# A change to a kernel

A Trainium2 kernel in raw Bass. Each change is traced through the code before it is run; then its result is given, and at the end why.

## The inputs

From the reference program:

~~~python
D_MODEL = 2048
BATCH = 1
SEQ = 256
DEPTH = 1
DEC_BATCH = 8
DEC_SEQ = 1
PAST_LEN = 2048
PAGE_SIZE = 128
MIX_WIDTH = D_MODEL
RW_WIDTH = MIX_WIDTH // 2
RW_HEAD = 64
RW_HEADS = RW_WIDTH // RW_HEAD
RW_LORA_W = 64
RW_LORA_A = 64
RW_LORA_G = 160
RW_COLS = 3 * RW_WIDTH + RW_LORA_W + RW_LORA_A + RW_LORA_G
RW_SPLITS = (RW_WIDTH, 2 * RW_WIDTH, 3 * RW_WIDTH, 3 * RW_WIDTH + RW_LORA_W, 3 * RW_WIDTH + RW_LORA_W + RW_LORA_A)
RW_LNX_EPS = 64e-5
NSA_WIDTH = MIX_WIDTH - RW_WIDTH
NSA_DK = 64
NSA_HEADS = NSA_WIDTH // NSA_DK
NSA_KV_HEADS = 4
NSA_GROUP = NSA_HEADS // NSA_KV_HEADS
NSA_KV = NSA_KV_HEADS * NSA_DK
CMP_STRIDE = 16
CMP_BLOCK = 2 * CMP_STRIDE
CMP_HID = 128
SLC_BLOCK = 64
SLC_RATIO = SLC_BLOCK // CMP_STRIDE
N_SEL = 16
WINDOW = 512
NSA_QBLK = 64
NSA_SPLITS = tuple(NSA_WIDTH + i * NSA_KV for i in range(7))
NSA_COLS = NSA_WIDTH + 6 * NSA_KV + 3 * NSA_HEADS
IN_COLS = RW_COLS + NSA_COLS
MEM_TOKENS = 256
X_HEADS = 4
X_HEAD_DIM = 128
~~~

The reference program's inputs, by name, type and shape:

~~~text
x_prompt: float32 [1, 256, 2048]
x_sample: float32 [8, 1, 2048]
mem_prompt: float32 [1, 256, 2048]
state_rwkv_shift: float32 [8, 3360]
state_rwkv_wkv: float32 [8, 16, 64, 64]
cache_cmp_k: float32 [160, 128, 4, 64]
cache_cmp_v: float32 [160, 128, 4, 64]
cache_slc_k: float32 [160, 128, 4, 64]
cache_slc_v: float32 [160, 128, 4, 64]
cache_win_k: float32 [8, 512, 4, 64]
cache_win_v: float32 [8, 512, 4, 64]
cache_mem_k: float32 [8, 256, 4, 128]
cache_mem_v: float32 [8, 256, 4, 128]
page_table: int32 [8, 16]
norm_mix_g: float32 [2048]
w_in: float32 [2048, 5968]
rw_mu: float32 [3360]
rw_w0: float32 [1024]
rw_w2: float32 [64, 1024]
rw_a0: float32 [1024]
rw_a2: float32 [64, 1024]
rw_g2: float32 [160, 1024]
rw_k_k: float32 [1024]
rw_k_a: float32 [1024]
rw_r_k: float32 [16, 64]
rw_lnx_g: float32 [1024]
rw_lnx_b: float32 [1024]
cmp_w1: float32 [2, 32, 64, 128]
cmp_b1: float32 [2, 128]
cmp_w2: float32 [2, 128, 64]
nsa_norm_g: float32 [1024]
w_out: float32 [2048, 2048]
norm_x_g: float32 [2048]
mem_norm_g: float32 [2048]
xq: float32 [2048, 512]
xk: float32 [2048, 512]
xv: float32 [2048, 512]
xo: float32 [512, 2048]
norm_ffn_g: float32 [2048]
peer_wq: float32 [2048, 2048]
peer_sub_keys: float32 [8, 2, 128, 128]
peer_u: float32 [16384, 2048]
peer_v: float32 [16384, 2048]
norm_f_g: float32 [2048]
~~~

## The kernel

This version passes the check below. Parts that the changes do not touch are left out, as marked.

~~~python
from contextlib import ExitStack
import numpy as np
import concourse.bass as bass
from concourse import mybir
ALU = mybir.AluOpType
ACT = mybir.ActivationFunctionType
AX = mybir.AxisListType.X
F32 = mybir.dt.float32
U32 = mybir.dt.uint32
I32 = mybir.dt.int32
BF16 = mybir.dt.bfloat16
ds = bass.DynSlice
P = 128
D = 2048
KC = D // P
TP, TS = 256, 8
T = TP + TS
RWC = 27
C_R, C_K, C_V, C_WA, C_G = 0, 8, 16, 24, 25
C_Q, C_KC, C_VC, C_KS, C_VS, C_KW, C_VW, C_GL = 27, 35, 37, 39, 41, 43, 45, 47
NCH = 48
CH = 32
NB = TP // CH
NCB = TP // 16 - 1
N_PHYS = 160
PG = 16
NCS = 127
NBLK = 33
RING = 4
# ... lines 30 to 50 left out
    def put(name, v, rows=P):
# ... lines 52 to 81 left out
        def sb(st, name, shape, dt=F32):
            names[0] += 1
            return st.enter_context(nc.sbuf_tensor(f"{name}_{names[0]}", shape, dt))
        def sem(name):
            names[0] += 1
            return top.enter_context(nc.semaphore(f"{name}_{names[0]}"))
        ps = top.enter_context(nc.psum_tensor("ps", [P, 8, 512], F32))
        con = sb(top, "con", [P, NCON])
        vec = sb(top, "vec", [P, NVEC])
        def cst(name, rows=P):
            a, n = CON[name]
            return con[0:rows, a:a + n]
# ... lines 94 to 96 left out
        ident, ones, bones = cst("ident"), cst("ones"), cst("bones")
        dve_step, act_step, pool_step = sem("dve_step"), sem("act_step"), sem("pool_step")
        steps = {"dve": 0, "act": 0, "pool": 0}
        def link(eng, ins):
            steps["dve"] += 1
            ins.then_inc(dve_step, 1)
            eng.wait_ge(dve_step, steps["dve"])
# ... lines 104 to 222 left out
        g.sb = sb
        g.sem = sem
        g.ps = ps
        g.cst = cst
        g.vcol = vcol
        g.ident = ident
        g.ones = ones
        g.bones = bones
        g.link = link
# ... lines 232 to 253 left out
                uT = sb(s3, "uT", [P, NCH, T])
# ... lines 255 to 270 left out
            wv = sb(st, "wv", [P, KC, 512])
# ... lines 272 to 294 left out
    nc, d, ps = g.nc, g.d, g.ps
# ... lines 296 to 324 left out
    nc, ps = g.nc, g.ps
# ... lines 326 to 339 left out
def rwkv(g, uT, cat):
    nc, d, ps, sb, sem, link, alink = g.nc, g.d, g.ps, g.sb, g.sem, g.link, g.alink
    ident, vcol, cst = g.ident, g.vcol, g.cst
    g.loads([(d["o_shift"], uT[:, 0:RWC, TP - 1:T])])
    with ExitStack() as st:
# ... lines 345 to 349 left out
        with ExitStack() as s1:
# ... lines 351 to 358 left out
            with nc.Block() as block:
# ... lines 360 to 379 left out
                def _(act):
# ... lines 381 to 384 left out
                    for m in range(8):
# ... lines 386 to 388 left out
                        act.activation(gg[:, m, :], ps[:, 3 * (m % 2) + 2, 0:T], ACT.Copy).then_inc(s_sig, 1)
# ... lines 390 to 460 left out
def rwkv_prompt(g, uT, kp, b_, sg, tmp, rt, y):
    nc, d, ps, sb, sem, link, alink = g.nc, g.d, g.ps, g.sb, g.sem, g.link, g.alink
    ident, cst = g.ident, g.cst
    r, kk, v = uT[:, 0:8, 0:TP], uT[:, 8:16, 0:TP], uT[:, 16:24, :]
    bt, kt = b_[:, :, 0:TP], kp[:, :, 0:TP]
    with ExitStack() as st:
        pc = sb(st, "pc", [P, NB, 8])
        state = sb(st, "state", [P, NB + 1, 8, 64])
# ... lines 469 to 471 left out
        with nc.Block() as block:
            @block.vector
            def _(dve):
# ... lines 475 to 484 left out
                dve.tensor_tensor(kt, e, kt, ALU.mult).then_inc(s_x, 1)
# ... lines 486 to 489 left out
            def _(act):
                act.wait_ge(s_cum, 1)
                act.activation(e, cum, ACT.Exp, scale=DECAY).then_inc(s_e, 1)
                act.wait_ge(s_x, 1)
                act.activation(e, cum, ACT.Exp, scale=-DECAY).then_inc(s_e, 1)
                act.wait_ge(s_x, 2)
                act.activation(e, t2, ACT.Exp, scale=DECAY).then_inc(s_e, 1)
# ... lines 497 to 499 left out
        with nc.Block() as block:
# ... lines 501 to 512 left out
            def _(dve):
                for m in range(8):
                    dve.wait_ge(s_mm, m + 1)
                    dve.tensor_tensor(y[:, m, 0:TP], ps[:, m % 4, 0:TP], y[:, m, 0:TP], ALU.add).then_inc(s_used, 1)
        g.loads([(d["o_pwkv"], state[:, NB, :, :])])
def rwkv_tile(g, tile, uT, bt, kt, v, pc, state, qT, y, spare):
    nc, ps, sb, sem, link = g.nc, g.ps, g.sb, g.sem, g.link
    ident, cst = g.ident, g.cst
    tok = slice(tile * P, (tile + 1) * P)
    tri = cst("tri")
    with ExitStack() as st:
        rows4 = sb(st, "rows4", [P, 4, 8, P])
        w = sb(st, "w", [P, 16, P])
        at = sb(st, "at", [P, 4, 8, 64])
        s_tr, s_cp = sem("rows_turned"), sem("rows_copied")
        with nc.Block() as block:
            @block.tensor
            def _(pe):
                for m in range(8):
                    if m >= 4:
                        pe.wait_ge(s_cp, m - 3)
                    for n, src in enumerate((uT[:, 8 + m, tok], bt[:, m, tok], kt[:, m, tok], v[:, m, tok])):
                        mm = pe.transpose(ps[:, m % 4, n * P:(n + 1) * P], src, ident)
                    mm.then_inc(s_tr, 1)
            @block.vector
            def _(dve):
                for m in range(8):
                    dve.wait_ge(s_tr, m + 1)
                    dve.tensor_copy(rows4[:, :, m, :], ps[:, m % 4, :].rearrange("p (n c) -> p n c", n=4)
                                    ).then_inc(s_cp, 1)
# ... lines 543 to 555 left out
        with nc.Block() as block:
            @block.tensor
            def _(pe):
                def step(n, grp, B, b0):
                    heads = heads_of(grp)
                    if n == 0:
                        for i, (m, h) in enumerate(heads):
                            rows = slice(64 * h, 64 * h + 64)
                            arm = uT[rows, m:m + 9:8, tok]
                            half = slice(256 * (i % 2), 256 * (i % 2) + 256)
# ... lines 566 to 603 left out
                    else:
                        for i, (m, h) in enumerate(heads):
                            rows = slice(64 * h, 64 * h + 64)
                            for c in range(4):
                                tk = slice(CH * c, CH * c + CH)
# ... lines 609 to 621 left out
            def _(dve):
                def answer(n, grp, B, b0, count):
                    def wide(x):
                        return x.rearrange("p i t -> p (i t)")
                    if n == 0:
                        strict = tri[:, 0:P].unsqueeze(1).broadcast_to([P, 2, P])
                        incl = tri[:, P:2 * P].unsqueeze(1).broadcast_to([P, 2, P])
                        for i2 in range(2):
# ... lines 630 to 635 left out
                            last = dve.tensor_tensor(B["rk"][:, 0, two, :], bankk[:, :, 0, :], incl, ALU.mult)
                    elif n == 1:
# ... lines 638 to 641 left out
                        last = dve.tensor_copy(wide(B["nv"][:, 0, :, :]), ps[:, b0 + 1, 0:256])
                    elif n < 10:
                        q = (n - 2) // 2
                        a, b = q % 2, (q + 1) % 2
                        if n % 2 == 0:
                            if q < 3:
                                dve.tensor_copy(wide(B["xs"][:, b, :, :]), ps[:, b0 + 1, :])
                            last = dve.tensor_copy(wide(B["ms"][:, b, :, :]), ps[:, b0, :])
                        else:
                            dve.wait_ge(s_v, count - 1)
                            last = dve.tensor_tensor(wide(B["rs"][:, b, :, :]), ps[:, b0 + 2, :],
                                                     wide(B["rs"][:, a, :, :]), ALU.add)
                    elif n == 10:
                        last = dve.tensor_copy(wide(w[:, 4 * grp:4 * grp + 4, :]), ps[:, b0 + 3, :])
                    elif n == 11:
                        m2 = slice(2 * grp, 2 * grp + 2)
                        dve.tensor_tensor(qT[:, m2, tok], ps[:, b0, 0:256].rearrange("p (m t) -> p m t", m=2),
                                          uT[:, m2, tok], ALU.add)
                        last = dve.tensor_copy(y[:, m2, tok], ps[:, b0 + 1, 0:256].rearrange("p (m t) -> p m t", m=2))
                    else:
                        m2 = slice(2 * grp, 2 * grp + 2)
                        for h in range(2):
                            rows = slice(64 * h, 64 * h + 64)
                            eye = ident[rows, rows].unsqueeze(1).broadcast_to([64, 2, 64])
                            for c in range(4):
                                last = dve.tensor_tensor(at[rows, c, m2, :], ps[rows, b0 + c, 0:P].rearrange(
                                    "p (m j) -> p m j", m=2), eye, ALU.add)
                    last.then_inc(s_v, 1)
                count = 0
                for two in range(2):
                    for n in range(STEPS):
                        for k in range(2):
                            dve.wait_ge(s_pe, count + 1)
                            answer(n, 2 * two + k, bufs[k], 4 * k, count)
                            count += 1
        s_st, s_ev = sem("state_mm"), sem("state_new")
# ... lines 678 to 705 stand in the diff
    ident = g.ident
    with ExitStack() as st:
        S = sb(st, "S", [P, 64, 64])
        big = sb(st, "big", [P, 64, 64])
        vs = sb(st, "vs", [P, 6, 64])
        packed = sb(st, "packed", [P, 6, TS, 8])
        sa = sb(st, "sa", [P, 64])
        yr = sb(st, "yr", [P, 64])
        s_in, s_pk, s_tr, s_cp, s_y, s_yt, s_out = (sem(n) for n in (
            "st_in", "packed", "turned", "rows", "y_rows", "y_turned", "st_out"))
        with nc.Block() as block:
            @block.sync
            def _(sp):
                sp.dma_start(S[:, :, :].rearrange("p i j -> p (i j)"), d["wkv"]).then_inc(s_in, 16)
                sp.wait_ge(s_y, 1)
                sp.dma_start(d["o_swkv"], S[:, :, :].rearrange("p i j -> p (i j)")).then_inc(s_out, 16)
                sp.wait_ge(s_out, 16)
            @block.tensor
            def _(pe):
# ... lines 725 to 731 left out
                mm.then_inc(s_tr, 1)
# ... lines 733 to 738 left out
            def _(dve):
# ... lines 740 to 743 left out
                dve.wait_ge(s_tr, 1)
                dve.tensor_copy(vs[:, :, :].rearrange("p n c -> p (n c)"), ps[:, 0, 0:384]).then_inc(s_cp, 1)
                dve.wait_ge(s_cp, 2)
# ... lines 747 to 759 left out
                dve.tensor_reduce(yr[:, :], big[:, :, :], AX, ALU.add).then_inc(s_y, 1)
# ... lines 761 to 764 left out
            def _(act):
                act.wait_ge(s_cp, 1)
                act.activation(vs[:, 5, :], vs[:, 5, :], ACT.Exp, scale=DECAY).then_inc(s_cp, 1)
def nsa_prompt(g, uT, cat):
    nc, d, ps, sb, sem, link = g.nc, g.d, g.ps, g.sb, g.sem, g.link
    ident, cst, vcol = g.ident, g.cst, g.vcol
    with ExitStack() as st:
        vnat = sb(st, "vnat", [P, 2, 2, 256])
        gates = sb(st, "gates", [P, 2, 48])
        kcb = sb(st, "kcb", [P, 2, NCB])
        vcb = sb(st, "vcb", [NCB, 4, 64])
        with ExitStack() as s1:
# ... lines 777 to 779 left out
            s_in, s_sg, s_mm, s_cp, s_h = (sem(n) for n in ("np_in", "np_gates", "np_mm", "np_copied", "np_hid"))
            with nc.Block() as block:
# ... lines 782 to 819 left out
                def _(act):
                    act.activation(uT[0:48, C_GL, :], uT[0:48, C_GL, :], ACT.Sigmoid).then_inc(s_sg, 1)
                    for kv in range(2):
                        act.wait_ge(s_mm, 4 + kv)
                        for h in range(2):
                            act.activation(hid[:, kv, h, :, :],
                                           ps[:, 3 + 2 * kv + h, 0:2 * NCB].rearrange("p (a c) -> p a c", a=2),
                                           ACT.Gelu_apprx_tanh, bias=vcol("b1", kv)).then_inc(s_h, 1)
                @block.vector
                def _(dve):
                    for n in range(2):
                        dve.wait_ge(s_mm, n + 1)
                        dve.tensor_copy(vnat[:, n, :, :].rearrange("p t c -> p (t c)"), ps[:, n, :])
                    dve.wait_ge(s_mm, 3)
                    dve.tensor_copy(gates[:, :, :].rearrange("p t c -> p (t c)"), ps[:, 2, 0:96])
                    dve.wait_ge(s_mm, 6)
# ... lines 836 to 843 stand in the diff
        s_pad, s_sc, s_m, s_nm, s_ex, s_p, s_tr, s_pt, s_pv, s_o = (sem(n) for n in (
            "padded", "scores", "masked", "maxima", "exps", "weights", "turned", "turned_copied", "products", "taken"))
        with nc.Block() as block:
            @block.tensor
            def _(pe):
# ... lines 849 to 867 stand in the diff
                    pair = u // 2
                    if h == 0 and pair >= 2:
                        pe.wait_ge(s_o, pair - 1)
                    kc = (2 * p + h) * 64
# ... lines 872 to 884 stand in the diff
                pv(N - 1)
            @block.vector
# ... lines 887 to 911 stand in the diff
                    dst = gates_p[:, t, :].rearrange("p (h n) -> p h n", n=3)
                    dve.tensor_copy(dst[:, :, 0:2], src[:, :, 1:3])
                    dve.tensor_scalar(dst[:, :, 2], src[:, :, 0], cst("cvalid")[:, t:t + 1], None, ALU.mult)
                link(dve, dve.memset(S[:, :, 2, :], NEG))
                for u in range(N + 1):
                    if u < N:
                        first(u)
                    if u >= 1:
                        second(u - 1)
# ... lines 921 to 937 stand in the diff
                    act.activation(cat[:, 8 + 4 * p + gq, t * P:(t + 1) * P], ps[:, 6 + pair % 2, 0:P],
                                   ACT.Copy).then_inc(s_o, 1)
                for u in range(N + 2):
                    if u < N:
                        exps(u)
                    if 1 <= u <= N:
                        copy(u - 1)
                    if u >= 3 and u % 2 == 1:
                        take((u - 3) // 2)
def nsa_sample(g, uT, cat):
    nc, d, ps, sb, sem, link, alink = g.nc, g.d, g.ps, g.sb, g.sem, g.link, g.alink
    ident, ones, cst, vcol = g.ident, g.ones, g.cst, g.vcol
    PW = 2 * P
    with ExitStack() as st:
        free = uT[:, 0:RWC, :].rearrange("p c t -> p (c t)")
        Q = free[:, 0:16 * P]
        vcb = sb(st, "vcb", [P, 8, 256])
# ... lines 955 to 986 left out
        with ExitStack() as s1:
# ... lines 988 to 998 left out
            with nc.Block() as block:
                @block.sync
                def _(sp):
                    sp.dma_start(w1[:, :, :, :], d["cmp_w1"]).then_inc(s_in, 16)
                    sp.dma_start(w2[:, :, :], d["cmp_w2"]).then_inc(s_in, 16)
                    for b in range(TS):
                        if b >= 2:
                            sp.wait_ge(s_done, b - 1)
                        with sp.Fori(0, PG) as j:
                            page = sp.value_load(ptab[0:1, ds(j + b * PG, 1)], min_val=0, max_val=N_PHYS - 1)
# ... lines 1009 to 1012 left out
                def _(pe):
                    pe.wait_ge(s_in, 32)
                    for b in range(TS):
                        pe.wait_ge(s_pg[b % 2], 16 * PG * (b // 2 + 1))
# ... lines 1017 to 1054 left out
                def _(act):
                    for m in range(2 * TS):
                        act.wait_ge(s_lh, 2 * m + 1)
                        act.activation(lo[:, :], ps[:, 5, :], ACT.Copy).then_inc(s_lo, 1)
                        act.wait_ge(s_hs, m + 1)
                        act.activation(hid[:, :, :], hs[:, :, :], ACT.Gelu_apprx_tanh, bias=vcol("b1", m % 2)
                                       ).then_inc(s_hid, 1)
                @block.vector
                def _(dve):
                    for m in range(2 * TS):
                        dve.wait_ge(s_lh, 2 * m + 2)
                        dve.wait_ge(s_lo, m + 1)
                        dve.tensor_tensor(hs[:, :, :], ps[:, 6, :].rearrange("p (k c) -> p k c", k=4)[:, :, 1:P],
                                          lo[:, :].rearrange("p (k c) -> p k c", k=4)[:, :, 0:NCS], ALU.add
                                          ).then_inc(s_hs, 1)
                        dve.wait_ge(s_cb, m + 1)
                        if m % 2 == 0:
                            if m >= 2:
                                dve.wait_ge(s_c, m // 2)
                            dve.tensor_copy(kcb[:, :, :], ps[:, 7, 0:256].rearrange("p (a c) -> p a c", a=2)[:, :, 0:NCS]
                                            ).then_inc(s_cbc, 1)
                        else:
# ... lines 1077 to 1088 stand in the diff
            with nc.Block() as block:
# ... lines 1090 to 1101 stand in the diff
                    dve.tensor_copy(wk[:, :, :, 0], uT[:, C_KW:C_KW + 2, TP:T].rearrange("p a b -> p b a")
                                    ).then_inc(s_new, 1)
                @block.tensor
                def _(pe):
                    pe.wait_ge(s_new, 1)
                    for b in range(TS):
                        for p in range(2):
                            pe.matmul(ps[:, 5, :], q_of(p, b), wk[:, b, p, :],
                                      start=(b == 0 and p == 0), stop=(b == TS - 1 and p == 1))
                            pe.matmul(ps[:, 6, 0:1], q_of(p, b), uT[:, C_KS + p, TP + b:TP + b + 1],
                                      start=(b == 0 and p == 0), stop=(b == TS - 1 and p == 1))
        A_W, A_C, A_N, A_E = 2048, 2560, 2560 + NCS, 2560 + P
        W = sb(st, "W", [P, A_E])
        pT = sb(st, "pT", [P, 21, P])
        nm, sm, gr = (sb(st, n, [P, 3]) for n in ("nm", "sm", "gr"))
        with ExitStack() as s1:
            imp = sb(s1, "imp", [32, 4 * NBLK + 4])
            ims = sb(s1, "ims", [32, NBLK])
            wk2 = sb(s1, "wk2", [32, NBLK])
# ... lines 1121 to 1123 left out
            with nc.Block() as block:
                @block.vector
                def _(dve):
                    link(dve, dve.tensor_copy(W[:, A_C:A_C + NCS], ps[:, 4, 0:NCS]))
                    link(dve, dve.tensor_reduce(nm[:, 0:1], W[:, A_C:A_C + NCS], AX, ALU.max))
                    dve.tensor_scalar(nm[:, 0:1], nm[:, 0:1], -0.125, None, ALU.mult).then_inc(s_v, 1)
# ... lines 1130 to 1159 left out
                    dve.tensor_scalar(nm[:, 1:3], nm[:, 1:3], -0.125, None, ALU.mult).then_inc(s_v, 1)
# ... lines 1161 to 1169 left out
                def _(act):
                    act.wait_ge(s_v, 1)
                    act.activation(W[:, A_C:A_N], W[:, A_C:A_N], ACT.Exp, scale=0.125, bias=nm[:, 0:1],
                                   accum_out=sm[:, 0:1]).then_inc(s_a, 1)
                    act.wait_ge(s_v, 4)
                    act.activation(W[:, 0:A_W], W[:, 0:A_W], ACT.Exp, scale=0.125, bias=nm[:, 1:2],
                                   accum_out=sm[:, 1:2])
                    act.activation(W[:, A_N:A_E], W[:, A_N:A_E], ACT.Exp, scale=0.125, bias=nm[:, 1:2])
                    act.activation(W[:, A_W:A_C], W[:, A_W:A_C], ACT.Exp, scale=0.125, bias=nm[:, 2:3],
                                   accum_out=sm[:, 2:3]).then_inc(s_a, 1)
                @block.tensor
                def _(pe):
                    pe.wait_ge(s_v, 2)
                    pe.matmul(ps[0:32, 7, 0:NCS], cst("gsum"), W[:, A_C:A_N], start=True, stop=True).then_inc(s_p, 1)
                    pe.wait_ge(s_v, 3)
                    pe.matmul(ps[:, 7, P:P + NBLK], cst("gexp", 32), wk2[:, :], start=True, stop=True).then_inc(s_p, 1)
        with ExitStack() as s1:
            wv = sb(s1, "wv", [P, TS, 4, PW])
            diag = sb(s1, "diag", [P, 2, P])
# ... lines 1189 to 1194 stand in the diff
                @block.sync
# ... lines 1196 to 1209 stand in the diff
                    for n in range(2):
                        pe.matmul(ps[:, 6, n * P:(n + 1) * P], ones, diag[:, n, :], start=True, stop=True)
                    for n in range(21):
                        if n % 4 == 0 and n >= 8:
                            pe.wait_ge(s_cp, n // 4 - 1)
                        w = P if n < 20 else NCS
                        mm = pe.transpose(ps[0:w, (n // 4) % 2, (n % 4) * P:(n % 4 + 1) * P], W[:, n * P:n * P + w], ident)
                        if n % 4 == 3 or n == 20:
# ... lines 1218 to 1236 stand in the diff
                    link(dve, dve.tensor_scalar(diag[:, 1, :], ident, W[:, A_W:A_W + 1], None, ALU.mult))
                    dve.memset(W[:, A_W:A_W + 1], 0.0).then_inc(s_d, 1)
                    for n in range(6):
# ... lines 1240 to 1256 stand in the diff
                            src = o[rows, 64 * p:64 * p + 64].rearrange("q (b k e) -> q k e b", b=8, k=2)[:, h]
                            dve.tensor_copy(cat[rows, 8 + 4 * p:12 + 4 * p, TP:T], src)
def cross(g, memk, memv, xT, ring):
    nc, d, ps, sb, sem, link = g.nc, g.d, g.ps, g.sb, g.sem, g.link
    ident, cst = g.ident, g.cst
    SC = float(P) ** -0.5
    with ExitStack() as st:
        qx = sb(st, "qx", [P, 4, T])
        ox = sb(st, "ox", [P, 4, T])
        wo = sb(st, "wo", [P, 4, D])
        ck = sb(st, "ck", [P, TS, 4, TP])
        cv = sb(st, "cv", [P, TS, 2, 512])
# ... lines 1269 to 1279 left out
        S = sb(st, "S", [P, 9, TP])
        pT = sb(st, "pT", [P, 9, 2, P])
        mx, nm, sm, rs = (sb(st, n, [P, 9]) for n in ("mx", "nm", "sm", "rs"))
        s_q, s_sc, s_nm, s_ex, s_p, s_tr, s_cp, s_pv, s_o = (sem(n) for n in (
            "x_q", "x_scores", "x_max", "x_exp", "x_weights", "x_turned", "x_copied", "x_products", "x_taken"))
        with nc.Block() as block:
            @block.tensor
            def _(pe):
# ... lines 1288 to 1297 left out
                for u in range(9):
                    r = P if u < 8 else 32
                    pe.wait_ge(s_p, u + 1)
                    if u >= 2:
                        pe.wait_ge(s_cp, u - 1)
                    for m in range(2):
                        mm = pe.transpose(ps[:, 5 + u % 2, m * P:m * P + r], S[0:r, u, m * P:(m + 1) * P], ident[0:r, 0:r])
                    mm.then_inc(s_tr, 1)
                for u in range(8):
                    h = u // 2
                    pe.wait_ge(s_cp, u + 1)
                    if u >= 4:
                        pe.wait_ge(s_o, u - 3)
# ... lines 1311 to 1313 left out
                    mm.then_inc(s_pv, 1)
                pe.wait_ge(s_cp, 9)
# ... lines 1316 to 1320 left out
                mm.then_inc(s_pv, 1)
            @block.vector
            def _(dve):
# ... lines 1324 to 1326 left out
                for u in range(9):
# ... lines 1328 to 1331 left out
                    dve.tensor_scalar(nm[0:r, u:u + 1], mx[0:r, u:u + 1], -SC, None, ALU.mult).then_inc(s_nm, 1)
                for u in range(9):
# ... lines 1334 to 1336 left out
                    dve.tensor_scalar(S[0:r, u, :], S[0:r, u, :], rs[0:r, u:u + 1], None, ALU.mult).then_inc(s_p, 1)
                for u in range(9):
                    r = P if u < 8 else 32
                    dve.wait_ge(s_tr, u + 1)
                    dve.tensor_copy(pT[:, u, :, 0:r], ps[:, 5 + u % 2, 0:TP].rearrange("p (m t) -> p m t", m=2)[:, :, 0:r]
                                    ).then_inc(s_cp, 1)
                for u in range(8):
                    dve.wait_ge(s_pv, u + 1)
                    dve.tensor_copy(ox[:, u // 2, (u % 2) * P:(u % 2 + 1) * P], ps[:, u % 4, 0:P]).then_inc(s_o, 1)
                dve.wait_ge(s_pv, 9)
# ... lines 1347 to 1349 left out
            def _(act):
                for u in range(9):
                    r = P if u < 8 else 32
                    act.wait_ge(s_nm, min(2 * (u // 2) + 2, 9))
                    act.activation(S[0:r, u, :], ps[0:r, u // 2, (u % 2) * TP:(u % 2 + 1) * TP], ACT.Exp, scale=SC,
                                   bias=nm[0:r, u:u + 1], accum_out=sm[0:r, u:u + 1]).then_inc(s_ex, 1)
        s_mm, s_add = sem("xo_products"), sem("xo_added")
        with nc.Block() as block:
# ... lines 1358 to 1367 left out
            def _(dve):
                for m in range(KC):
                    dve.wait_ge(s_mm, m + 1)
                    dve.tensor_tensor(xT[:, m, :], ps[:, m % 4, 0:T], xT[:, m, :], ALU.add).then_inc(s_add, 1)
def peer(g, xT, ring):
    nc, d, ps, sb, sem, link = g.nc, g.d, g.ps, g.sb, g.sem, g.link
    s_keys, s_res = g.sem("keys_in"), g.sem("residual_out")
    with ExitStack() as st:
        jT, gT = (sb(st, n, [P, T]) for n in ("jT", "gT"))
        rows = sb(st, "rows", [P, T], U32)
        chosen_i = sb(st, "chosen_i", [P, 3, P], BF16)
        H = sb(st, "H", [P, 2, T, P // 2])
# ... lines 1380 to 1394 left out
def activate(g, hf, H, q, keys, spare, s_keys, jT, gT, rows, chosen_i, ring):
    nc, d, ps, sb, sem, link = g.nc, g.d, g.ps, g.sb, g.sem, g.link
    ident, cst = g.ident, g.cst
    landed, used, drained = g.landed, g.used, g.drained
    r0, N = g.rounds[0], P // RING
    g.rounds[0] += N
    LOW = -3e38
    PER = 4
    assert 3 * PER * RING <= P // 2
    with ExitStack() as st:
# ... lines 1405 to 1420 left out
        s_mm, s_cp, s_v, s_e, s_r, s_tr, s_ct = (sem(n) for n in (
            "key_scores", "scores_copied", "shifted", "exps", "choices", "choices_turned", "choices_copied"))
        parts = [(0, P), (P, P), (TP, TS)]
        with nc.Block() as block:
# ... lines 1425 to 1433 left out
            def _(pe):
# ... lines 1435 to 1444 left out
                for t, (a, n) in enumerate(parts):
# ... lines 1446 to 1455 left out
                    mm.then_inc(s_tr, 1)
                rounds(3 * PER, N)
            @block.scalar
            def _(act):
                def rounds(a, b, half=0):
                    with act.Fori(a, b) as i:
                        for k in range(RING):
                            act.wait_ge(used[k], i + (r0 + 1))
                            to = H[:, half, :, ds(i * RING + (k - half * (P // 2)), 1)].rearrange("p t j -> p (t j)")
                            act.activation(to, ps[:, k, 0:T], ACT.Gelu_apprx_tanh).then_inc(drained[k], 1)
                for t, (a, n) in enumerate(parts):
# ... lines 1467 to 1469 left out
                    for c in range(4):
                        ins = act.activation(s[0:n, 4 * c:4 * c + 4, :].rearrange("p a k -> p (a k)"), ps[0:n, 4 + c, :],
                                             ACT.Copy)
                    ins.then_inc(s_cp, 1)
                    rounds(PER * t, PER * t + PER - 1)
                    act.wait_ge(s_v, t + 1)
                    act.activation(res[0:n, 2, :], res[0:n, 2, :], ACT.Exp).then_inc(s_e, 1)
# ... lines 1477 to 1481 left out
            def _(dve):
                def top16(n, x, y, vals, idx, count):
                    for c in range(count):
                        last = dve.max(vals[0:n, c, 0:8], x[0:n, c, :])
                    link(dve, last)
                    for c in range(count):
                        dve.max_index(idx[0:n, c, 0:8], vals[0:n, c, 0:8], x[0:n, c, :])
                        last = dve.match_replace(y[0:n, c, :], vals[0:n, c, 0:8], x[0:n, c, :], LOW)
                    link(dve, last)
                    for c in range(count):
                        last = dve.max(vals[0:n, c, 8:16], y[0:n, c, :])
                    link(dve, last)
                    for c in range(count):
                        last = dve.max_index(idx[0:n, c, 8:16], vals[0:n, c, 8:16], y[0:n, c, :])
                    link(dve, last)
                for t, (a, n) in enumerate(parts):
                    dve.wait_ge(s_cp, t + 1)
# ... lines 1499 to 1506 left out
                    dve.tensor_tensor(res[0:n, 2, :].rearrange("p (h k) -> p h k", k=16), cv[0:n, :, :],
                                      cv[0:n, :, 0:1].broadcast_to([n, 8, 16]), ALU.subtract).then_inc(s_v, 1)
# ... lines 1509 to 1524 left out
                    dve.tensor_tensor(ex, ex, z[0:n, :].unsqueeze(2).broadcast_to([n, 8, 16]), ALU.mult).then_inc(s_r, 1)
                    dve.wait_ge(s_tr, t + 1)
# ... lines 1527 to 1538 left out
def combine(g, jT, gT, rows, chosen_i, H, xT, ring):
    nc, d, ps, sb, sem, link = g.nc, g.d, g.ps, g.sb, g.sem, g.link
    cst = g.cst
# ... lines 1542 to 1546 left out
    F = [low[:, KC * T:KC * T + D], high[:, 0:D], high[:, D:2 * D]]
# ... lines 1548 to 1555 left out
    N = len(groups)
# ... lines 1557 to 1706 left out
    wide = np.zeros((D, NCH * P), w.dtype)
# ... lines 1708 to 1770 left out
~~~

## The check

Each version is built for the chip and then run in the instruction-level simulator with its race detector on. The run must end, and the outputs must be finite and agree with the reference within bounds. A version can fail by a data race, a semaphore race, a deadlock, NaN or inf, wrong values, a read of memory that it has not written, or a refusal by the build. The simulator fills memory that was never written with NaN and refuses most reads of bytes that still belong to an earlier tile. The race detector takes semaphore waits and drains, with what follows from them, as order. Queue order serves between TensorE's matmuls and transposes, except in the row-tile case below; on another engine it does not order a compute instruction's write after an earlier compute instruction's read, whatever the distance. It also counts as data races, when nothing orders them, two engines on one PSUM bank and 32-partition quadrant, reads included; two matmuls from different row tiles of one tiling mode into one bank and quadrant; and two Pool instructions in which different Q7 cores both read or both write the same 16 partitions, the cores being counted from each operand's start partition. A wait on an engine's compute instruction covers its earlier compute instructions. Most reads of SBUF or PSUM bytes last written under another tensor's name are refused, padding included.

## Change 1, to the kernel above

~~~diff
--- before.py
+++ after.py
@@ -678,28 +678,35 @@
         with nc.Block() as block:
             @block.tensor
             def _(pe):
+                for m in range(8):
+                    for h in range(2):
+                        rows = slice(64 * h, 64 * h + 64)
+                        for c in range(4):
+                            tk = slice(CH * c, CH * c + CH)
+                            pe.matmul(ps[rows, c, m * 64:m * 64 + 64], rows4[tk, 1, m, 64 * h:64 * h + 64],
+                                      w[tk, 4 * (m // 2) + 2 * h + m % 2, 64:P], start=(m == 0), stop=False,
+                                      tile_position=(CH * c, 64 * h), skip_group_check=True)
+                        for c in range(4):
+                            tk = slice(CH * c, CH * c + CH)
+                            pe.matmul(ps[rows, c, m * 64:m * 64 + 64], rows4[tk, 2, m, 64 * h:64 * h + 64],
+                                      rows4[tk, 3, m, 64 * h:64 * h + 64], start=False, stop=False,
+                                      tile_position=(CH * c, 64 * h), skip_group_check=True)
                 for c in range(4):
-                    tk = slice(CH * c, CH * c + CH)
                     if c >= 1:
                         pe.wait_ge(s_ev, c)
                     for m in range(8):
                         for h in range(2):
                             rows = slice(64 * h, 64 * h + 64)
-                            out = ps[rows, c % 2, m * 64:m * 64 + 64]
-                            pos = (CH * c, 64 * h)
-                            pe.matmul(out, rows4[tk, 1, m, 64 * h:64 * h + 64], w[tk, 4 * (m // 2) + 2 * h + m % 2, 64:P],
-                                      start=True, stop=False, tile_position=pos)
-                            pe.matmul(out, rows4[tk, 2, m, 64 * h:64 * h + 64], rows4[tk, 3, m, 64 * h:64 * h + 64],
-                                      start=False, stop=False, tile_position=pos)
-                            mm = pe.matmul(out, at[rows, c, m, :], state[rows, 4 * tile + c, m, :],
-                                           start=False, stop=True)
+                            mm = pe.matmul(ps[rows, c, m * 64:m * 64 + 64], at[rows, c, m, :],
+                                           state[rows, 4 * tile + c, m, :], start=False, stop=(m == 7),
+                                           skip_group_check=True)
                     mm.then_inc(s_st, 1)
             @block.vector
             def _(dve):
                 for c in range(4):
                     dve.wait_ge(s_st, c + 1)
                     n = 4 * tile + c
-                    dve.tensor_tensor(state[:, n + 1, :, :], ps[:, c % 2, :].rearrange("p (m j) -> p m j", m=8),
+                    dve.tensor_tensor(state[:, n + 1, :, :], ps[:, c, :].rearrange("p (m j) -> p m j", m=8),
                                       pc[:, n, :].unsqueeze(2).broadcast_to([P, 8, 64]), ALU.mult).then_inc(s_ev, 1)
 def rwkv_sample(g, r, v, kk, kp, b_, sg, y):
     nc, d, ps, sb, sem, link = g.nc, g.d, g.ps, g.sb, g.sem, g.link
@@ -836,8 +843,8 @@
                     dve.tensor_copy(kcb[:, :, :].rearrange("p a c -> p (a c)"), ps[:, 7, 0:2 * NCB])
                     dve.tensor_copy(vcb[:, :, :].rearrange("p a c -> p (a c)"), ps[0:NCB, 7, 64:320])
         gates_p = sb(st, "gates_p", [P, 2, 48])
-        S = sb(st, "S", [P, 2, 3, TP])
-        mx, nm, sm, gr = (sb(st, n, [P, 2, 3]) for n in ("mx", "nm", "sm", "gr"))
+        S = sb(st, "S", [P, 3, 3, TP])
+        mx, nm, sm, gr = (sb(st, n, [P, 3, 3]) for n in ("mx", "nm", "sm", "gr"))
         pT = sb(st, "pT", [P, 2, 5, P])
         units = [(p, gq, t, h) for p in range(2) for gq in range(4) for t in range(2) for h in range(2)]
         N = len(units)
@@ -849,19 +856,23 @@
                 def scores(u):
                     p, gq, t, h = units[u]
                     rows = slice(64 * h, 64 * h + 64)
+                    w = (t + 1) * P
                     q = uT[rows, C_Q + 4 * p + gq, t * P:(t + 1) * P]
                     if u >= 2:
                         pe.wait_ge(s_m, u - 1)
-                    pe.matmul(ps[:, h, 0:TP], q, uT[rows, C_KS + p, 0:TP], start=True, stop=True)
-                    pe.matmul(ps[:, h, TP:2 * TP], q, uT[rows, C_KW + p, 0:TP], start=True, stop=True)
+                    pe.matmul(ps[:, h, 0:w], q, uT[rows, C_KS + p, 0:w], start=True, stop=True)
+                    pe.matmul(ps[:, h, TP:TP + w], q, uT[rows, C_KW + p, 0:w], start=True, stop=True)
                     pe.matmul(ps[:, 2 + h, 0:NCB], q, kcb[rows, p, :], start=True, stop=True).then_inc(s_sc, 1)
                 def turn(u):
+                    t = units[u][2]
                     pe.wait_ge(s_p, u + 1)
-                    if u >= 1:
-                        pe.wait_ge(s_pt, u)
-                    for n in range(4):
-                        pe.transpose(ps[:, 4, n * P:(n + 1) * P], S[:, u % 2, n // 2, (n % 2) * P:(n % 2 + 1) * P], ident)
-                    pe.transpose(ps[0:NCB, 5, 0:P], S[:, u % 2, 2, 0:NCB], ident).then_inc(s_tr, 1)
+                    if u >= 2:
+                        pe.wait_ge(s_pt, u - 1)
+                    for n in range(2):
+                        for kt in range(t + 1):
+                            k = n * (t + 1) + kt
+                            pe.transpose(ps[:, 4 + u % 2, k * P:(k + 1) * P], S[:, u % 3, n, kt * P:(kt + 1) * P], ident)
+                    pe.transpose(ps[0:NCB, 2 + u % 2, P:2 * P], S[:, u % 3, 2, 0:NCB], ident).then_inc(s_tr, 1)
                 def pv(u):
                     p, gq, t, h = units[u]
                     pe.wait_ge(s_pt, u + 1)
@@ -872,13 +883,14 @@
                     out = ps[64 * h:64 * h + 64, 6 + pair % 2, 0:P]
                     for n in range(2):
                         for kt in range(t + 1):
-                            pe.matmul(out, vnat[:, n, kt, kc:kc + 64], pT[:, u % 2, 2 * n + kt, :],
+                            pe.matmul(out, vnat[:, n, kt, kc:kc + 64], pT[:, u % 2, n * (t + 1) + kt, :],
                                       start=(n == 0 and kt == 0), stop=False)
                     pe.matmul(out, vcb[:, 2 * p + h, :], pT[0:NCB, u % 2, 4, :], start=False, stop=True).then_inc(s_pv, 1)
                 scores(0)
+                scores(1)
                 for u in range(N):
-                    if u + 1 < N:
-                        scores(u + 1)
+                    if u + 2 < N:
+                        scores(u + 2)
                     turn(u)
                     if u >= 1:
                         pv(u - 1)
@@ -887,25 +899,28 @@
             def _(dve):
                 def first(u):
                     p, gq, t, h = units[u]
+                    w = (t + 1) * P
                     dve.wait_ge(s_sc, u + 1)
-                    if u >= 2:
-                        dve.wait_ge(s_tr, u - 1)
-                    mask = cst("causal")[:, t * TP:(t + 1) * TP].unsqueeze(1).broadcast_to([P, 2, TP])
-                    dve.tensor_tensor(S[:, u % 2, 0:2, :], ps[:, h, :].rearrange("p (a k) -> p a k", a=2), mask, ALU.add)
-                    dve.tensor_tensor(S[:, u % 2, 2, 0:NCB], ps[:, 2 + h, 0:NCB],
+                    if u >= 3:
+                        dve.wait_ge(s_tr, u - 2)
+                    mask = cst("causal")[:, t * TP:t * TP + w].unsqueeze(1).broadcast_to([P, 2, w])
+                    dve.tensor_tensor(S[:, u % 3, 0:2, 0:w], ps[:, h, :].rearrange("p (a k) -> p a k", a=2)[:, :, 0:w], mask,
+                                      ALU.add)
+                    dve.tensor_tensor(S[:, u % 3, 2, 0:NCB], ps[:, 2 + h, 0:NCB],
                                       cst("cmask")[:, t * NCB:(t + 1) * NCB], ALU.add).then_inc(s_m, 1)
                     dve.wait_ge(s_m, u + 1)
-                    link(dve, dve.tensor_reduce(mx[:, u % 2, :], S[:, u % 2, :, :], AX, ALU.max))
-                    dve.tensor_scalar(nm[:, u % 2, :], mx[:, u % 2, :], -0.125, None, ALU.mult).then_inc(s_nm, 1)
+                    link(dve, dve.tensor_reduce(mx[:, u % 3, :], S[:, u % 3, :, 0:w], AX, ALU.max))
+                    dve.tensor_scalar(nm[:, u % 3, :], mx[:, u % 3, :], -0.125, None, ALU.mult).then_inc(s_nm, 1)
                 def second(u):
                     p, gq, t, h = units[u]
+                    w = (t + 1) * P
                     a = ((2 * p + h) * 4 + gq) * 3
                     dve.wait_ge(s_ex, u + 1)
-                    link(dve, dve.reciprocal(gr[:, u % 2, :], sm[:, u % 2, :]))
-                    link(dve, dve.tensor_tensor(gr[:, u % 2, :], gr[:, u % 2, :], gates_p[:, t, a:a + 3], ALU.mult))
-                    dve.tensor_scalar(S[:, u % 2, 2, 0:NCB], S[:, u % 2, 2, 0:NCB], gr[:, u % 2, 2:3], None, ALU.mult)
-                    dve.tensor_tensor(S[:, u % 2, 0:2, :], S[:, u % 2, 0:2, :],
-                                      gr[:, u % 2, 0:2].unsqueeze(2).broadcast_to([P, 2, TP]), ALU.mult
+                    link(dve, dve.reciprocal(gr[:, u % 3, :], sm[:, u % 3, :]))
+                    link(dve, dve.tensor_tensor(gr[:, u % 3, :], gr[:, u % 3, :], gates_p[:, t, a:a + 3], ALU.mult))
+                    dve.tensor_scalar(S[:, u % 3, 2, 0:NCB], S[:, u % 3, 2, 0:NCB], gr[:, u % 3, 2:3], None, ALU.mult)
+                    dve.tensor_tensor(S[:, u % 3, 0:2, 0:w], S[:, u % 3, 0:2, 0:w],
+                                      gr[:, u % 3, 0:2].unsqueeze(2).broadcast_to([P, 2, w]), ALU.mult
                                       ).then_inc(s_p, 1)
                 for t in range(2):
                     src = gates[:, t, :].rearrange("p (h n) -> p h n", n=3)
@@ -921,17 +936,20 @@
             @block.scalar
             def _(act):
                 def exps(u):
+                    w = (units[u][2] + 1) * P
                     act.wait_ge(s_nm, u + 1)
-                    for n, w in enumerate((TP, TP, NCB)):
-                        ins = act.activation(S[:, u % 2, n, 0:w], S[:, u % 2, n, 0:w], ACT.Exp, scale=0.125,
-                                             bias=nm[:, u % 2, n:n + 1], accum_out=sm[:, u % 2, n:n + 1])
+                    for n, k in enumerate((w, w, NCB)):
+                        ins = act.activation(S[:, u % 3, n, 0:k], S[:, u % 3, n, 0:k], ACT.Exp, scale=0.125,
+                                             bias=nm[:, u % 3, n:n + 1], accum_out=sm[:, u % 3, n:n + 1])
                     ins.then_inc(s_ex, 1)
                 def copy(u):
+                    k = 2 * (units[u][2] + 1)
                     act.wait_ge(s_tr, u + 1)
                     if u >= 2:
                         act.wait_ge(s_pv, u - 1)
-                    act.activation(pT[:, u % 2, 0:4, :].rearrange("p n t -> p (n t)"), ps[:, 4, :], ACT.Copy)
-                    act.activation(pT[0:NCB, u % 2, 4, :], ps[0:NCB, 5, 0:P], ACT.Copy).then_inc(s_pt, 1)
+                    act.activation(pT[:, u % 2, 0:k, :].rearrange("p n t -> p (n t)"), ps[:, 4 + u % 2, 0:k * P], ACT.Copy)
+                    act.activation(pT[0:NCB, u % 2, 4, :], ps[0:NCB, 2 + u % 2, P:2 * P], ACT.Copy
+                                   ).then_inc(s_pt, 1)
                 def take(pair):
                     p, gq, t, _ = units[2 * pair]
                     act.wait_ge(s_pv, 2 * pair + 2)
@@ -1077,12 +1095,12 @@
                             dve.tensor_copy(vcb[0:NCS, m // 2, :], ps[0:NCS, 7, 256:512]).then_inc(s_cbc, 1)
         VS = 4
         vpages = sb(st, "vpages", [P, VS, PG, PW])
-        s_vp = [sem(f"vpages{k}") for k in range(VS)]
-        def value_pages(eng, b):
-            with eng.Fori(0, PG) as j:
+        s_vp = [[sem(f"vpages{k}_{m}") for m in range(4)] for k in range(VS)]
+        def value_pages(eng, b, m):
+            with eng.Fori(4 * m, 4 * m + 4) as j:
                 page = eng.value_load(ptab[0:1, ds(j + b * PG, 1)], min_val=0, max_val=N_PHYS - 1)
                 eng.dma_start(vpages[:, b % VS, ds(j, 1), :],
-                              d["slc_v"][ds(page, 1), :, :].rearrange("a p n -> p a n")).then_inc(s_vp[b % VS], 16)
+                              d["slc_v"][ds(page, 1), :, :].rearrange("a p n -> p a n")).then_inc(s_vp[b % VS][m], 16)
         with ExitStack() as s1:
             wk = sb(s1, "wk", [P, TS, 2, 512])
             s_in, s_new, s_w = sem("window_in"), sem("window_new"), sem("window_scores")
@@ -1090,12 +1108,14 @@
                 @block.sync
                 def _(sp):
                     sp.dma_start(wk[:, :, :, :], d["win_k"]).then_inc(s_in, 16)
-                    value_pages(sp, 0)
-                    value_pages(sp, 2)
+                    for m in range(4):
+                        value_pages(sp, 0, m)
+                        value_pages(sp, 2, m)
                 @block.scalar
                 def _(act):
-                    value_pages(act, 1)
-                    value_pages(act, 3)
+                    for m in range(4):
+                        value_pages(act, 1, m)
+                        value_pages(act, 3, m)
                 @block.vector
                 def _(dve):
                     dve.wait_ge(s_in, 16)
@@ -1189,6 +1209,7 @@
             o = sb(s1, "o", [P, P])
             t = sb(s1, "t", [P, P])
             t2 = sb(s1, "t2", [P, P])
+            wide = sb(s1, "wide", [P, 512])
             s_in, s_d, s_tr, s_cp, s_pv, s_o, s_z = (sem(n) for n in (
                 "wv_in", "diag_made", "w_turned", "w_copied", "pv_done", "o_copied", "zeroed"))
             with nc.Block() as block:
@@ -1196,14 +1217,16 @@
                 def _(sp):
                     sp.dma_start(wv[:, :, :, :], d["win_v"]).then_inc(s_in, 16)
                     sp.wait_ge(g.stored, g.n_stored[0])
-                    for b in range(VS, TS, 2):
-                        sp.wait_ge(s_pv, b - VS + 1)
-                        value_pages(sp, b)
+                    for m in range(4):
+                        sp.wait_ge(s_pv, m + 1)
+                        value_pages(sp, VS, m)
+                        value_pages(sp, VS + 2, m)
                 @block.scalar
                 def _(act):
-                    for b in range(VS + 1, TS, 2):
-                        act.wait_ge(s_pv, b - VS + 1)
-                        value_pages(act, b)
+                    for m in range(4):
+                        act.wait_ge(s_pv, m + 1)
+                        value_pages(act, VS + 1, m)
+                        value_pages(act, VS + 3, m)
                 @block.tensor
                 def _(pe):
                     pe.wait_ge(s_d, 1)
@@ -1218,19 +1241,30 @@
                             mm.then_inc(s_tr, 1)
                     pe.wait_ge(s_cp, 6)
                     pe.wait_ge(s_in, 16)
-                    for b in range(TS):
-                        pe.wait_ge(s_vp[b % VS], 16 * PG * (b // VS + 1))
-                        for p in range(2):
-                            cols = slice(p * 64 + b * 8, p * 64 + b * 8 + 8)
-                            pc = slice(p * P, (p + 1) * P)
-                            for n in range(16):
-                                pe.matmul(ps[:, 7, cols], vpages[:, b % VS, n, pc], pT[:, n, cols],
-                                          start=(n == 0), stop=False)
-                            for n in range(4):
-                                pe.matmul(ps[:, 7, cols], wv[:, b, n, pc], pT[:, 16 + n, cols], start=False, stop=False)
-                            mm = pe.matmul(ps[:, 7, cols], vcb[0:NCS, b, pc], pT[0:NCS, 20, cols],
-                                           start=False, stop=True)
-                        mm.then_inc(s_pv, 1)
+                    def cols(half, bb):
+                        a = 32 * (2 * half + bb // 2)
+                        return slice(a, a + 32)
+                    for half in range(2):
+                        def product(bb, w, x, start=False, stop=False):
+                            return pe.matmul(ps[32 * bb:32 * bb + 32, 7, half * PW:(half + 1) * PW], w, x, start=start,
+                                             stop=stop, tile_position=(0, 32 * bb))
+                        for n in range(16):
+                            for bb in range(4):
+                                if n % 4 == 0:
+                                    pe.wait_ge(s_vp[bb][n // 4], 64 * (half + 1))
+                                mm = product(bb, pT[:, n, cols(half, bb)], vpages[:, bb, n, :], start=(n == 0))
+                            if n % 4 == 3:
+                                mm.then_inc(s_pv, 1)
+                        for n in range(4):
+                            for bb in range(4):
+                                product(bb, pT[:, 16 + n, cols(half, bb)], wv[:, 4 * half + bb, n, :])
+                        for bb in range(4):
+                            mm = product(bb, pT[0:NCS, 20, cols(half, bb)], vcb[0:NCS, 4 * half + bb, :], stop=True)
+                    mm.then_inc(s_pv, 1)
+                    pe.wait_ge(s_o, 1)
+                    for n in range(4):
+                        mm = pe.transpose(ps[:, 5, n * P:(n + 1) * P], wide[:, n * P:(n + 1) * P], ident)
+                    mm.then_inc(s_z, 1)
                 @block.vector
                 def _(dve):
                     dve.tensor_scalar(diag[:, 0, :], ident, W[:, A_N:A_E], None, ALU.mult)
@@ -1240,17 +1274,27 @@
                         dve.wait_ge(s_tr, n + 1)
                         k = 4 if n < 5 else 1
                         w = P if n < 5 else NCS
-                        dve.tensor_copy(pT[0:w, 4 * n:4 * n + k, :].rearrange("p n t -> p (n t)"), ps[0:w, n % 2, 0:k * P]
-                                        ).then_inc(s_cp, 1)
+                        to = pT[0:w, 4 * n:4 * n + k, :].rearrange("q n (c p r) -> q n p c r", p=2, r=16)
+                        of = ps[0:w, n % 2, 0:k * P].rearrange("q (n p c r) -> q n p c r", p=2, c=4, r=16)
+                        dve.tensor_copy(to, of).then_inc(s_cp, 1)
                     for n, (c0, dst) in enumerate(((C_VS, t), (C_VW, t2))):
                         new = uT[:, c0:c0 + 2, TP:T]
                         dve.tensor_tensor(dst[:, :].rearrange("p (a b r) -> p a b r", a=2, b=8),
                                           ps[:, 6, n * P:(n + 1) * P].rearrange("p (a b r) -> p a b r", a=2, b=8),
                                           new.unsqueeze(3).broadcast_to([P, 2, 8, 8]), ALU.mult)
                     link(dve, dve.memset(o[:, 0:1], 0.0))
-                    dve.wait_ge(s_pv, TS)
                     link(dve, dve.tensor_tensor(t[:, :], t[:, :], t2[:, :], ALU.add))
-                    link(dve, dve.tensor_tensor(o[:, :], ps[:, 7, 0:P], t[:, :], ALU.add))
+                    dve.wait_ge(s_pv, 9)
+                    dve.tensor_copy(wide[:, :], ps[:, 7, :]).then_inc(s_o, 1)
+                    dve.wait_ge(s_z, 1)
+                    back = ps[:, 5, :].rearrange("q (h p f r) -> q h p f r", h=2, p=2, f=2)
+                    sums = [x[:, :].rearrange("q (p h f c e) -> q p h f c e", p=2, h=2, f=2, c=2) for x in (o, t)]
+                    for p in range(2):
+                        for c in range(2):
+                            a = 40 * c + 16 * p
+                            last = dve.tensor_tensor(sums[0][:, p, :, :, c, :], back[:, :, p, :, a:a + 8],
+                                                     sums[1][:, p, :, :, c, :], ALU.add)
+                    link(dve, last)
                     for p in range(2):
                         for h in range(2):
                             rows = slice(64 * h, 64 * h + 64)
~~~

### Trace

1. The diff, hunk by hunk.
   - `rwkv_tile`: the row-tiled products for all four chunks go first, chunk c into bank c. The `at` products then accumulate, and DVE reads bank c instead of `c % 2`. `start` only at m == 0.
   - `nsa_prompt` allocations: `S`, `mx`, `nm`, `sm`, `gr` go from two slots to three.
   - `nsa_prompt` PE: widths become `w = (t+1)*P`. Turned weights go to bank `4 + u % 2`, and compressed ones to `ps[0:NCB, 2 + u % 2, P:2*P]`. `scores` runs two units ahead.
   - `nsa_prompt` DVE and ACT: slots `u % 3`, `s_tr` wait at `u - 2`, new banks in `copy`.
   - `nsa_sample` pages: `s_vp` becomes 4x4 semaphores, with pages loaded in quarters.
   - `nsa_sample` final block: new `wide`, weights as stationary operand in four column tiles of bank 7, `s_pv` counting to 9, a turn back through bank 5, `s_o` and `s_z`.

2. `rwkv_tile`: does `start=(m == 0)` lose sums? For bank c and rows 64h, the first matmul is m=0 with start, which clears the two quadrants of that half only. At m=0 the second product finds its bits set and adds. At m=1 the columns 64:128 are clear, so the first product overwrites and the second adds. The `at` products find set bits and add. The h=1 start clears quadrants 2 and 3 only. The sums are right.

3. Row tiles there: in the first phase bank c receives only row tile 32c, so no two 32-row tiles share a bank. In the second phase h=0 and h=1 write different quadrants. The pair of a 32-row product and a 64-row product on one bank is of two tiling modes. DVE reads bank c after `s_st` c+1, when the PE has only banks c+1 and up left, and it starts each after `s_ev` c. At c=3 the wait is 3, and DVE's third product has given it. Closed.

4. `nsa_prompt`, slots of `S`: `first(u)` overwrites slot u%3, last read by `turn(u-3)`. `if u >= 3: dve.wait_ge(s_tr, u - 2)` means that `turn(u-3)` is complete. For u=3 the value is 1, and for u=31 it is 29. `memset(S[:, :, 2, :], NEG)` fills row 2 of all three slots, and the reduction reads only 0:w, all written. At t=0, `exps` and `turn` also stay inside 0:128. No unwritten read.

5. Banks 0 and 1: `scores(u+2)` waits `s_m >= u+1`, so `first(u)` has read bank h. Banks 4 and 5: `turn(u)` waits `s_pt >= u-1`, so `copy(u-2)` is over. These two hold.

6. Banks 2 and 3 now have two uses: scores at columns 0:15 and turned weights at 128:256. Is ACT's read kept from later scores? `copy(u)` reads bank 2+u%2, and the next scores there after `scores(u+2)` are `scores(u+4)`. The PE first passes `pv(u)`, in iteration u+1, which waits `s_pt >= u+1`. That side is ordered.

7. Is `turn(u)` kept from DVE's read of `scores(u+2)` in the same bank? By hand for u=0. The PE queue holds `scores(0)`, `scores(1)`, `scores(2)`, `turn(0)`. `scores(2)` (h=0) writes bank 2 and raises `s_sc` to 3. `turn(0)` then waits only `pe.wait_ge(s_p, 1)`, as `u >= 2` is false, and writes `ps[0:15, 2, 128:256]`.

8. The DVE queue is `first(0)`, `first(1)`, `second(0)`, `first(2)`. `second(0)` raises `s_p` to 1. Then `first(2)` waits `s_sc >= 3`, has no `s_tr` wait as 2 < 3, and reads `ps[:, 2 + h, 0:NCB]` with h=0, that is, bank 2 on all quadrants. So after `s_p` = 1 and `s_sc` = 3, the PE may write bank 2 quadrant 0 while DVE reads it. Neither event waits for the other: `turn(0)` needs no `s_m` of 3, and `first(2)` needs no `s_tr` of 1.

9. A middle trip, u=10: `turn(10)` waits `s_p >= 11` and `s_pt >= 9`, and writes bank 2. `first(12)` waits `s_sc >= 13` and `s_tr >= 10`, which is `turn(9)`. `scores(12)`, just before `turn(10)`, waited `s_m >= 11`, not 13. The pair stays unordered. At the last, `turn(29)` against `first(31)` in bank 3 is the same. Disjoint columns are no help: the Trainium skill's PSUM page states that different addresses in one bank and quadrant still collide, a TensorE write with a VectorE read included.

10. ACT adds another pair: `copy(0)` waits `s_tr >= 1` and reads bank 2 partitions 0:15, and `first(2)` may read the same bank at that time. Reads against reads count too.

11. Page semaphores in `nsa_sample`: each `s_vp[k][m]` gets 4 DMAs of 16, hence 64, then 128 after the refill; the PE waits `64 * (half + 1)`. Refill m waits `s_pv >= m + 1`, given after pages 4m..4m+3 of all four slots are used. `s_pv` reaches 4 + 4 + 1 = 9, which DVE awaits. No deadlock: refills depend on half 0 only.

12. Bank 7 there: the column tiles differ and the row tile is always 0. Half 1's start clears bits but leaves half 0's data. The turn back: batch b = 4h + 2f + c lies at partition 32(2f + c) + 16p + 8c + e, which splits to f and 40c + 16p + e, matching `a = 40 * c + 16 * p`. `sums` has column 64p + 8b + e. Values agree. `wide` is written after `s_pv` 9 and read after `s_o` 1, and bank 5 is read after `s_z` 1. The copy into `pT` has four free dimensions, within the four step/count pairs of an operand.

13. Space: `wide` adds 2 KiB and the third slots about 3 KiB; the total cannot be formed from the printed lines.

14. Weighing: the arithmetic and counts come out right, and the only fault found is the shared use of banks 2 and 3. It rests on missing order from the first trips, whatever the timing. The forecast is a PSUM bank conflict between `turn(0)` and `first(2)`, reported as a data race.

Verdict before the run: it fails with a data race (chance of passing: 4 in 100).

### Result

The version failed with a data race.

~~~text
PsumBankConflict: PSUM bank conflict (core 0): PE WRITE(ps) and the earlier DVE READ(ps) both use PSUM bank 2, partitions 0-31, and nothing orders them: the earlier instruction is DVE instruction #579 and engine PE is only synchronized with DVE instructions through #577.
Prior Instruction I-3963 : DVE TensorTensor out=[dt.float32@S_116_set+2048:[[2304, 128], [1, 15]]] in=[dt.float32@ps_set+1024:[[4096, 128], [1, 15]], dt.float32@con_1_set+1423:[[2139, 128], [1, 15]]] op=AluOpType.add  update:S[masked_124]++1
Current Instruction I-3455 :  PE Matmult out=[dt.float32@ps_set+1152:[[4096, 15], [1, 128]]] in=[dt.float32@con_1_set:[[2139, 128], [1, 128]], dt.float32@S_116_set+512:[[2304, 128], [1, 15]]] start_tensor_calc=True stop_tensor_calc=True is_transpose=True tile_size=(128, 32) tile_position=(0, 0)  update:S[turned_128]++1
~~~

## Trying a fix

Steps 7 and 8 found this. The PE write at `ps_set+1152`, from `S_116_set+512`, is `turn(0)`; the DVE read at `ps_set+1024`, into slot 2 at `+2048`, is `first(2)`. The repair tried here puts `turn(u)` after `first(u + 2)`; step 10's ACT pair then follows through `s_tr`.

~~~diff
--- before.py
+++ after.py
@@ -867,4 +867,5 @@
                     t = units[u][2]
                     pe.wait_ge(s_p, u + 1)
+                    pe.wait_ge(s_m, min(u + 3, N))
                     if u >= 2:
                         pe.wait_ge(s_pt, u - 1)
~~~

`first(u + 2)` needs `scores(u + 2)` and at most `turn(u - 1)`, both ahead of `turn(u)` in the PE queue, and `second(u)` needs only `exps(u)`, so no wait closes a cycle. The count ends at 32, which `min` respects. `copy(u)` follows through `s_tr`; `first(u + 4)` follows `pv(u)` through `s_sc`. No space is added. The remaining risk is the later `nsa_sample` code, which this run may not have reached. Chance of passing: 87 in 100.

The patched version passed the check.

The pass confirms that `turn(u)` placed behind `first(u + 2)` cures the conflict, ACT's copy included; the patched version was not run on a chip. It gives up the overlap of `turn(u)` with `first(u + 2)`. The wait also holds the transposes into bank `4 + u % 2`, which need no such order; just before the compressed transpose would do, untried. The message's offsets alone do not single out `turn(0)` and `first(2)`: `turn(12)` and `first(14)` have the same ones, the mask's included.

## Why change 1 failed

The rule, in both the message and the Trainium skill's PSUM page, is that two engines may not be on one bank and quadrant unordered, even at disjoint columns. Before the change the compressed weights were turned into bank 5, which the scores never touch, and `pe.wait_ge(s_pt, u)` ordered its reuse. By that page a chip that overlaps the two accesses raises `PSUM_COLLISION` and the reader mostly gets wrong data. The failing version on a chip: not run.

The trace in hindsight. The forecast before the first run was right. Steps 7 and 8 decided it, and both hold.

Step 9's later pairs recount correctly: `turn(10)` waits for 11 and 9, and `first(12)` for `s_tr` of 10. The message shows one pair only.

Step 10 named a second pair, ACT's `copy(0)` against `first(2)` in bank 2. The patched version still has both reads in that bank, but orders them: `first(2)` comes before `turn(0)`, and `copy(0)` after it.

The pass also bears out, for the simulator, the closings of steps 2 to 4, 11 and 12, and that the space left open in step 13 sufficed.

To carry over. When a change puts a second result into free columns of a PSUM bank, check its writer and reader on every engine against each older access of that bank and quadrant. When it also issues the older producer further ahead, include the reader of the unit that now runs ahead.
